# Two-layer trunk: gated state-space mixer, then gated sliding-window attention with sinks

A Trainium2 kernel in Tile, and a series of changes to it. Each change is traced through the code, then its result is given.

Weights stream in through `next_unit`, which loads two units ahead and splits each into a high and a low float32r part, so that `mac` and `out_unit` can form every product from three matmuls. The first layer runs eight groups of ten projection blocks; the dictionary `plan` fixes after which block the decay, `cb`, `tr`, `ymm`, `gate` and `norm` calls of a group are emitted, and the output units of the preceding group are interleaved with them. The second layer walks `B_ORDER`, and the list `pending` delays transposes, `attend`, `turn_p` and `pv` by a number of `tick` calls. Tile derives all semaphores from the tile accesses, and each tag's `bufs` decides how many tiles may be live. Layer norms follow both layers, and the last one writes `out`.

## The inputs

The reference program's inputs, by name, type and shape:

~~~text
x: float32 [1, 256, 2048]
positions: int32 [1, 256]
ln_g: float32 [2, 2048]
ln_b: float32 [2, 2048]
a_w_in: float32 [1, 2048, 10304]
a_conv_w: float32 [1, 4, 6144]
a_conv_b: float32 [1, 6144]
a_dt_bias: float32 [1, 64]
a_log: float32 [1, 64]
a_d: float32 [1, 64]
a_norm_w: float32 [1, 4096]
a_w_out: float32 [1, 4096, 2048]
kv_w: float32 [2048, 512]
kv_b: float32 [512]
b_w_in: float32 [1, 2048, 4096]
b_q_bias: float32 [1, 2048]
b_sinks: float32 [1, 32]
b_w_out: float32 [1, 2048, 2048]
~~~

## The kernel

This version passes the check below.

~~~python
import math
from contextlib import ExitStack
import concourse.bass as bass
import concourse.tile as tile
from concourse import mybir
from concourse._compat import with_exitstack
F32 = mybir.dt.float32
F32R = mybir.dt.float32r
I32 = mybir.dt.int32
AF = mybir.ActivationFunctionType
ALU = mybir.AluOpType
AX = mybir.AxisListType
P = 128
S = 256
D = 2048
KT = D // P
NG = 8
DI = 4096
KT2 = DI // P
NHD = 64
EPS = 1e-5
NR, NH, NL = 5, 4, 4
AHEAD = 2
TD, TS, CB0, TR0, Y0, CB1 = 5, 5, 8, 9, 10, 5
NORM_AT = 11
NFIRST = 2
FIRST = [(0, 2), (2, 4), (4, 6), (6, 9), (9, 12), (12, 16)]
ZPRI = 200
PRE = 1
CPRI = 0
OUT_AT = [[], [6, 7, 8, 9]] + [[3, 5, 7, 9]] * 5 + [[7]]
BLOCKS = list(range(10))
BLOCKS0 = [6, 7, 8, 9, 0, 1, 2, 3, 4, 5]
CB_AT, TR_AT, NSM = 3, 4, 7
B_ORDER = [("q", 0), ("g", 0), ("q", 1), ("g", 1), ("o", 0), ("q", 2), ("g", 2), ("o", 1),
           ("q", 3), ("g", 3), ("o", 2), ("o", 3)]
ALPHA = (2.0 * 2) ** 0.25
NEG = -1.0e30
TWO_PI = 2.0 * math.pi
CW1 = 6.28125
CW2 = 0.00193500518798828125
CW3 = TWO_PI - CW1 - CW2
ROUND = 12582912.0
QUANT = 1536.0
PC_CONV = 0
PC_D = PC_CONV + 48 * 5
PC_NW = PC_D + 32
PC_DTB = PC_NW + 32
PC_ALOG = PC_DTB + 1
PC_END = PC_ALOG + 1
@with_exitstack
def trunk(ctx: ExitStack, tc: tile.TileContext, A: dict, out: bass.AP, dbg=None):
    nc = tc.nc
    PSUM = bass.MemoryType.PSUM
    def pool(name, bufs=1, side=None, space=None, stack=ctx):
        kw = {"space": space} if space is not None else {}
        return stack.enter_context(
            tc.tile_pool(name=name, bufs=bufs, side=side, reuse_waits="tile", **kw)
        )
    cst = pool("cst")
    wp = pool("wp")
    mm_ps = pool("mm_ps", space=PSUM)
    ax_ps = pool("ax_ps", space=PSUM)
    dram = pool("dram", space=bass.MemoryType.DRAM)
    uid = [0]
    def nm(s):
        uid[0] += 1
        return f"{s}_{uid[0]}"
    def mm_tile():
        return mm_ps.tile([P, 512], F32, tag="mm", name=nm("mm"), bufs=4)
    def ax_tile():
        return ax_ps.tile([P, 512], F32, tag="ax", name=nm("ax"), bufs=4)
    cc = cst.tile([P, 896], F32, tag="cc", name="cc")
    ident = cc[:, 0:128]
    ones = cc[:, 128:256]
    mask_ssd = cc[:, 256:640]
    mask_a1 = cc[:, 640:896]
    mask_a0 = cc[:, 768:896]
    pc = cst.tile([P, PC_END], F32, tag="pc", name="pc")
    eps_t = cst.tile([P, 1], F32, tag="eps", name="eps_t")
    nc.gpsimd.memset(eps_t[:], EPS)
    class Unit:
        __slots__ = ("h", "l")
    def split_tiles(at):
        return [
            wp.tile([P, 2112], F32R, tag=tag, name=nm(tag), bufs=n)[:, at : at + 2048]
            for tag, n in (("wh", NH), ("wl", NL))
        ]
    def load_unit(src, at=0):
        u = Unit()
        hi, lo = split_tiles(at)
        raws = []
        for c in range(2):
            raw = wp.tile([P, 1024], F32, tag="wr", name=nm("wr"), bufs=NR)
            nc.sync.dma_start(raw[:], src[:, c * 1024 : (c + 1) * 1024])
            raws.append(raw)
        for c in range(2):
            sl = slice(c * 1024, (c + 1) * 1024)
            nc.scalar.activation(hi[:, sl], raws[c][:], AF.Copy)
            nc.vector.tensor_tensor(lo[:, sl], raws[c][:], hi[:, sl].bitcast(F32), ALU.subtract)
        u.h = hi
        u.l = lo
        return u
    def load_first(ss):
        us = [Unit() for _ in ss]
        for u in us:
            u.h, u.l = split_tiles(0)
        xraws = [
            ap.tile([P, 6, S], F32, tag="e", name=nm("xraw"), bufs=2),
            ap.tile([P, 6, S], F32, tag="e", name=nm("xraw"), bufs=2),
            ap.tile([P, 4, S], F32, tag="yz", name=nm("xraw"), bufs=1),
        ]
        for k0, k1 in FIRST:
            n = k1 - k0
            sl = slice(k0 * P, k1 * P)
            xraw = xraws[k0 // 6][:, k0 % 6 : k0 % 6 + n, :]
            for i, u in enumerate(us):
                raw = wp.tile([P, 1024], F32, tag="wr", name=nm("wr"), bufs=NR)[:, : n * P]
                nc.sync.dma_start(raw, ss[i][:, sl])
                if i == 0:
                    nc.sync.dma_start(xraw, A["xt"][:, k0:k1, :])
                nc.scalar.activation(u.h[:, sl], raw, AF.Copy)
                nc.vector.tensor_tensor(u.l[:, sl], raw, u.h[:, sl].bitcast(F32), ALU.subtract)
                if i == 0:
                    nc.scalar.activation(xH(k0, k1), xraw, AF.Copy)
                    nc.vector.tensor_tensor(xL(k0, k1), xraw, xH(k0, k1).bitcast(F32), ALU.subtract)
        return us
    srcs = [A["wdt"]]
    def wo_srcs(name, j):
        return [A[name][j * 4 + i] for i in range(4)]
    for g in range(NG):
        for b in range(10):
            srcs.append(A["wa"][g * 10 + b])
            if g > 0 and b in OUT_AT[g]:
                srcs.append(A["wo"][(g - 1) * 4 + OUT_AT[g].index(b)])
        if g > 0:
            srcs += [A["wo"][(g - 1) * 4 + i] for i in range(len(OUT_AT[g]), 4)]
    srcs += wo_srcs("wo", NG - 1) + [A["wkv"][i] for i in range(4)]
    shifted = set()
    for what, j in B_ORDER:
        if what == "g":
            shifted.update(range(len(srcs), len(srcs) + 4))
        srcs += wo_srcs({"q": "wq", "g": "wg", "o": "wb"}[what], j)
    units = []
    used = [0]
    def next_unit():
        if not units:
            units.extend(load_first(srcs[:NFIRST]))
            nc.sync.dma_start(pc[:], A["pc"])
        while len(units) < min(used[0] + 1 + AHEAD, len(srcs)):
            if len(units) == 5:
                nc.sync.dma_start(cc[:], A["cc"])
            if len(units) in (8, 9):
                i = len(units) - 8
                nc.sync.dma_start(xr[:, i, :], A["xk"][:, i, :])
                nc.scalar.activation(xr[:, i, :], xr[:, i, :], AF.Copy, scale=ALPHA)
            units.append(load_unit(srcs[len(units)], 16 if len(units) in shifted else 0))
        used[0] += 1
        return units[used[0] - 1]
    def mac(ps, ah, al, bh, bl, first, last):
        nc.tensor.matmul(ps, ah, bh, start=first, stop=False)
        nc.tensor.matmul(ps, ah, bl, start=False, stop=False)
        nc.tensor.matmul(ps, al, bh, start=False, stop=last)
    pending = []
    def later(n, fn):
        pending.append([n, fn])
    def tick():
        ready = []
        for it in list(pending):
            it[0] -= 1
            if it[0] <= 0:
                pending.remove(it)
                ready.append(it[1])
        for fn in ready:
            fn()
    def drain():
        while pending:
            tick()
    xp = pool("xp", side="right")
    xr = xp.tile([P, 2 * D + 120], F32, tag="xr", name="xr")[:, : 2 * D].rearrange("p (h d) -> p h d", h=2)
    a_stack = ExitStack()
    yp = pool("yp", stack=a_stack)
    w_stack = ExitStack()
    ap = pool("ap", stack=w_stack)
    class Split:
        def __init__(self, name, first, at0, at1):
            gap = (at1 - at0) % 256 // 4
            t = ap.tile([P, KT * S + 128], F32R, tag=name, name=name)
            a = at0 // 4
            b = a + first * S + gap
            self.first = first
            self.parts = [
                t[:, a : a + first * S].rearrange("p (k s) -> p k s", s=S),
                t[:, b : b + (KT - first) * S].rearrange("p (k s) -> p k s", s=S),
            ]
        def __call__(self, k0, k1):
            i = int(k0 >= self.first)
            assert i or k1 <= self.first
            o = self.first * i
            return self.parts[i][:, k0 - o : k1 - o, :]
    xH = Split("xH", 2, 0, 192)
    xL = Split("xL", 2, 64, 192)
    def out_unit(aH, aL, h, u, nb, first, rms=None):
        ps = mm_tile()
        hs = slice(h * P, (h + 1) * P)
        for k in range(4):
            ks = slice(k * 512, (k + 1) * 512)
            nc.tensor.matmul(ps[:], aH[:, k, hs], u.h[:, ks], start=k == 0, stop=False)
            nc.tensor.matmul(ps[:], aL[:, k, hs], u.h[:, ks], start=False, stop=False)
            nc.tensor.matmul(ps[:], aH[:, k, hs], u.l[:, ks], start=False, stop=k == 3)
        v = xr[:, h, nb * 512 : (nb + 1) * 512]
        if first:
            nc.vector.scalar_tensor_tensor(v, v, ALPHA, ps[:], ALU.mult, ALU.add)
        elif rms is not None:
            nc.vector.scalar_tensor_tensor(v, ps[:], rms[:, h : h + 1], v, ALU.mult, ALU.add)
        else:
            nc.vector.tensor_tensor(v, v, ps[:], ALU.add)
    def out_last(aH, aL, rms, stats, done):
        us = []
        for nb in range(4):
            us.append(next_unit())
            out_unit(aH, aL, 0, us[nb], nb, False, rms)
            stats(0, nb)
            if nb == 0:
                out_unit(aH, aL, 1, us[nb], nb, False, rms)
                stats(1, nb)
        done(0)
        for nb in range(1, 4):
            out_unit(aH, aL, 1, us[nb], nb, False, rms)
            stats(1, nb)
        done(1)
    def gemm_ws(us):
        pss = [mm_tile() for _ in us]
        for k0, k1 in FIRST:
            for ps, u in zip(pss, us):
                for k in range(k0, k1):
                    ks = slice(k * P, (k + 1) * P)
                    mac(
                        ps[:, :S], u.h[:, ks], u.l[:, ks], xH(k, k + 1)[:, 0, :], xL(k, k + 1)[:, 0, :],
                        k == 0, k == KT - 1,
                    )
        return pss
    dtx = ap.tile([P, 2, NHD], F32, tag="dtx", name="dtx")
    rtk = ap.tile([P, 2, 2 * NHD], F32, tag="rtk", name="rtk")
    rscr = dram.tile([P, S], F32, tag="rscr", name="rscr")
    def make_dt(ps):
        f = [ap.tile([P, S], F32, tag="sm", name=nm("f"), bufs=NSM) for _ in range(7)]
        u, e, rec, z, w, q, dt = [x[:] for x in f]
        nc.scalar.activation(u, ps[:, :S], AF.Identity, bias=pc[:, PC_DTB : PC_DTB + 1])
        nc.scalar.activation(e, u, AF.Abs)
        nc.scalar.activation(e, e, AF.Exp, scale=-1.0)
        aneg = ap.tile([P, 1], F32, tag="aneg", name="aneg")
        nc.scalar.activation(aneg[:], pc[:, PC_ALOG : PC_ALOG + 1], AF.Exp)
        nc.vector.tensor_scalar(aneg[:], aneg[:], -1.0, None, ALU.mult)
        nc.vector.tensor_scalar(rec, e, 2.0, None, ALU.add)
        nc.vector.reciprocal(rec, rec)
        nc.vector.tensor_tensor(z, e, rec, ALU.mult)
        nc.vector.tensor_tensor(w, z, z, ALU.mult)
        nc.vector.tensor_scalar(q, w, 1.0 / 15.0, None, ALU.mult)
        nc.vector.tensor_scalar(z, z, 2.0, None, ALU.mult)
        for d in (13.0, 11.0, 9.0, 7.0, 5.0, 3.0):
            nc.vector.scalar_tensor_tensor(q, q, 1.0 / d, w, ALU.add, ALU.mult)
        nc.vector.scalar_tensor_tensor(q, q, 1.0, z, ALU.add, ALU.mult)
        nc.vector.scalar_tensor_tensor(dt, u, 0.0, q, ALU.max, ALU.add)
        da, hi = e, rec
        nc.vector.tensor_scalar(da, dt, aneg[:], None, ALU.mult)
        nc.vector.tensor_scalar(hi, da, QUANT, None, ALU.add)
        nc.vector.tensor_scalar(hi, hi, QUANT, None, ALU.subtract)
        nc.vector.tensor_tensor(hi[64:128], da[64:128], hi[64:128], ALU.subtract)
        one = z
        nc.gpsimd.memset(one, 1.0)
        rc = w
        nc.vector.tensor_tensor_scan(rc, one, hi, 0.0, ALU.mult, ALU.add)
        nc.sync.dma_start(rscr[:], rc)
        return rc, dt, q
    def turn_dt(rc, dt, q):
        pt = ax_tile()
        for c in range(2):
            nc.tensor.transpose(pt[:, c * P : (c + 1) * P], rc[:, c * P : (c + 1) * P], ident)
            nc.tensor.transpose(
                pt[:, 256 + c * 64 : 320 + c * 64], dt[:64, c * P : (c + 1) * P], ident[:64, :64]
            )
        nc.scalar.copy(rtk[:], pt[:, :256].rearrange("p (c h) -> p c h", c=2))
        elo = q
        nc.scalar.activation(
            elo[:, :128].rearrange("p (c h) -> p c h", c=2), rtk[:, :, 64:128], AF.Exp, scale=-1.0
        )
        nc.vector.tensor_tensor(
            dtx[:], pt[:, 256:384].rearrange("p (c h) -> p c h", c=2),
            elo[:, :128].rearrange("p (c h) -> p c h", c=2), ALU.mult,
        )
    def conv_silu(ps, t, dst):
        def w(i):
            c = PC_CONV + t * 5 + i
            return pc[:, c : c + 1]
        a = ap.tile([P, S], F32, tag="cv", name=nm("cv"), bufs=3)
        with tc.high_priority(CPRI):
            nc.scalar.activation(a[:], ps[:, :S], AF.Identity, scale=w(3), bias=w(4))
            for sft in (1, 2, 3):
                nc.vector.scalar_tensor_tensor(
                    a[:, sft:], ps[:, : S - sft], w(3 - sft), a[:, sft:], ALU.mult, ALU.add
                )
        nc.scalar.activation(dst, a[:], AF.Tanh)
        nc.vector.scalar_tensor_tensor(dst, dst, 1.0, a[:], ALU.add, ALU.mult)
    rbs = {}
    es = {}
    def load_decay(g, hf):
        rb = ap.tile([P, 2, 4, S], F32, tag="rb", name=nm("rb"), bufs=1)
        h0 = g * 8 + hf * 4
        for part in range(2):
            nc.sync.dma_start(
                rb[:, part, :, :],
                rscr[part * 64 + h0 : part * 64 + h0 + 4, :]
                .rearrange("h q -> (h q)").partition_broadcast(P)
                .rearrange("p (h q) -> p h q", h=4),
            )
        rbs[g, hf] = rb
    def sum_decay(g, hf):
        rb = rbs[g, hf]
        h0 = g * 8 + hf * 4
        e = ap.tile([P, 4, 384], F32, tag="e", name=nm("e"), bufs=2)
        for h in range(4):
            nc.vector.scalar_tensor_tensor(
                e[:, h, :256], rb[:, 0, h, :], rtk[:, 0, h0 + h : h0 + h + 1], rb[:, 1, h, :],
                ALU.subtract, ALU.add,
            )
            nc.vector.scalar_tensor_tensor(
                e[:, h, 256:], rb[:, 0, h, 128:], rtk[:, 1, h0 + h : h0 + h + 1], rb[:, 1, h, 128:],
                ALU.subtract, ALU.add,
            )
        nc.vector.tensor_scalar(e[:], e[:], 80.0, None, ALU.min)
        es[g, hf] = e
    def exp_decay(g, hf):
        e = es[g, hf]
        nc.scalar.activation(e[:], e[:], AF.Exp)
    class G:
        pass
    gs = [G() for _ in range(NG)]
    def in_b(g, ps):
        gs[g].bt = ap.tile([P, S], F32, tag="bt", name=nm("bt"), bufs=1)
        conv_silu(ps, g * 6, gs[g].bt[:])
    def in_c(g, ps):
        gs[g].ct = ap.tile([P, S], F32, tag="ct", name=nm("ct"), bufs=1)
        conv_silu(ps, g * 6 + 1, gs[g].ct[:])
    def in_xs(g, i, ps):
        xs = ap.tile([P, S], F32, tag="sm", name=nm("xs"), bufs=NSM)
        conv_silu(ps, g * 6 + 2 + i, xs[:])
        gs[g].__dict__.setdefault("xs", {})[i] = xs
    def in_z(g, i, ps):
        z = ap.tile([P, S], F32, tag="zz", name=nm("z"), bufs=4)
        with tc.high_priority(ZPRI):
            nc.scalar.activation(z[:], ps[:, :S], AF.Tanh, scale=0.5)
            nc.vector.scalar_tensor_tensor(z[:], z[:], 1.0, ps[:, :S], ALU.add, ALU.mult)
        gs[g].__dict__.setdefault("z", {})[i] = z
    def cb(g):
        st = gs[g]
        cbm = ap.tile([P, 384], F32, tag="cbm", name=nm("cbm"), bufs=1)
        ps = ax_tile()
        nc.tensor.matmul(ps[:, :256], st.bt[:, :128], st.ct[:], start=True, stop=True)
        nc.tensor.matmul(ps[:, 256:384], st.bt[:, 128:], st.ct[:, 128:], start=True, stop=True)
        nc.vector.tensor_tensor(cbm[:], ps[:, :384], mask_ssd, ALU.mult)
        for hf in range(2):
            e = es[g, hf]
            nc.vector.tensor_tensor(
                e[:], e[:], cbm[:].unsqueeze(1).to_broadcast([P, 4, 384]), ALU.mult
            )
    def tr(g, i):
        st = gs[g]
        ps = ax_tile()
        for c in range(2):
            nc.tensor.transpose(
                ps[:, c * P : (c + 1) * P], st.xs[i][:, c * P : (c + 1) * P], ident
            )
        xd = ap.tile([P, 2, 2, 64], F32, tag="xd", name=nm("xd"), bufs=4)
        hh = g * 8 + 2 * i
        nc.vector.tensor_tensor(
            xd[:], ps[:, :256].rearrange("p (c h d) -> p c h d", c=2, h=2),
            dtx[:, :, hh : hh + 2].unsqueeze(3).to_broadcast([P, 2, 2, 64]), ALU.mult,
        )
        st.__dict__.setdefault("xd", {})[i] = xd
    def ymm(g, i):
        st = gs[g]
        if i == 0:
            st.yz = ap.tile([P, 4, S], F32, tag="yz", name=nm("yz"), bufs=1)
        ps = ax_tile()
        xd = st.xd[i]
        for c in range(2):
            cols = slice(c * 128, 256)
            for r in range(2):
                e = es[g, i // 2][:, 2 * (i % 2) + r, :]
                nc.tensor.matmul(
                    ps[64 * r : 64 * r + 64, cols], xd[:, c, r, :], e[:, 256:] if c else e[:, :256],
                    start=c == 0, stop=c == 1,
                )
        col = PC_D + g * 4 + i
        nc.vector.scalar_tensor_tensor(
            st.yz[:, i, :], st.xs[i][:], pc[:, col : col + 1], ps[:, :256], ALU.mult, ALU.add
        )
    def gate(g, i):
        st = gs[g]
        v = st.yz[:, i, :]
        nc.gpsimd.tensor_tensor(v, v, st.z[i][:], ALU.mult)
        q = ap.tile([P, S], F32, tag="sm", name=nm("sq"), bufs=NSM)
        nc.gpsimd.tensor_tensor(q[:], v, v, ALU.mult)
        if i == 0:
            st.ss = q
        else:
            nc.gpsimd.tensor_tensor(st.ss[:], st.ss[:], q[:], ALU.add)
        if i == 0:
            st.y = (
                yp.tile([P, 4, S], F32R, tag="yH", name=nm("yH"), bufs=2),
                yp.tile([P, 4, S], F32R, tag="yL", name=nm("yL"), bufs=2),
            )
        yH, yL = st.y
        c = PC_NW + g * 4 + i
        nc.scalar.activation(yH[:, i, :], v, AF.Copy, scale=pc[:, c : c + 1])
        nc.vector.scalar_tensor_tensor(
            yL[:, i, :], v, pc[:, c : c + 1], yH[:, i, :].bitcast(F32), ALU.mult, ALU.subtract
        )
    def norm(g):
        st = gs[g]
        ps = ax_tile()
        for h in range(2):
            nc.tensor.matmul(
                ps[:, h : h + 1], st.ss[:, h * P : (h + 1) * P], ones[:, 0:1], start=True, stop=True
            )
        r = yp.tile([P, 32], F32, tag="rms", name=nm("r"), bufs=2)[:, :2]
        nc.scalar.activation(r, ps[:, :2], AF.Ln, scale=1.0 / 2048.0, bias=eps_t[:])
        nc.scalar.activation(r, r, AF.Exp, scale=-0.5)
        st.rms = r
    def group(g):
        for b in range(10):
            if g == 0 and b < NFIRST - 1:
                ps = first_ps[b + 1]
            else:
                ps = gemm_ws([next_unit()])[0]
            k = BLOCKS0[b] if g == 0 else BLOCKS[b]
            if k >= 6:
                in_z(g, k - 6, ps)
            elif k >= 2:
                in_xs(g, k - 2, ps)
            else:
                (in_b, in_c)[k](g, ps)
            for fn, *a in plan.pop(10 * g + b, ()):
                fn(*a)
            if b in OUT_AT[g]:
                out_units(g - 1, [OUT_AT[g].index(b)])
        if g == NG - 1:
            out_units(g - 1, [1])
            last = [it for t in sorted(plan) for it in plan[t]]
            for fn, *a in last[:-1]:
                fn(*a)
            out_units(g - 1, [2])
            fn, *a = last[-1]
            fn(*a)
            out_units(g - 1, [3])
        elif g > 0:
            out_units(g - 1, range(len(OUT_AT[g]), 4))
    def out_units(g, nbs):
        for nb in nbs:
            u = next_unit()
            for h in range(2):
                out_unit(*gs[g].y, h, u, nb, False, gs[g].rms)
    first_ps = gemm_ws([next_unit() for _ in range(NFIRST)])
    for c0, c1 in ((PC_CONV, PC_CONV + 240), (PC_NW, PC_NW + 32)):
        nc.vector.tensor_scalar(pc[:, c0:c1], pc[:, c0:c1], 0.5, None, ALU.mult)
    with tc.high_priority():
        dts = make_dt(first_ps[0])
        load_decay(0, 0)
    cs = cst.tile([P, 2, 8], F32, tag="cs", name="cs")
    sn = cst.tile([P, 2, 8], F32, tag="sn", name="sn")
    def rotary():
        posi = ap.tile([P, 2], I32, tag="posi", name="posi")
        tc.keep_in_program_order(nc.gpsimd.dma_start(posi[:], A["pos"]))
        inv = ap.tile([P, 8], F32, tag="inv", name="inv")
        tc.keep_in_program_order(nc.gpsimd.dma_start(inv[:], A["inv"]))
        posf = ap.tile([P, 2], F32, tag="posf", name="posf")
        nc.vector.tensor_copy(posf[:], posi[:])
        ang = ap.tile([P, 2, 8], F32, tag="ang", name="ang")
        nn = ap.tile([P, 2, 8], F32, tag="nn", name="nn")
        for h in range(2):
            nc.vector.tensor_scalar(ang[:, h, :], inv[:], posf[:, h : h + 1], None, ALU.mult)
        nc.vector.tensor_scalar(nn[:], ang[:], 1.0 / TWO_PI, None, ALU.mult)
        nc.vector.tensor_scalar(nn[:], nn[:], ROUND, None, ALU.add)
        nc.vector.tensor_scalar(nn[:], nn[:], ROUND, None, ALU.subtract)
        for c in (CW1, CW2, CW3):
            nc.vector.scalar_tensor_tensor(ang[:], nn[:], -c, ang[:], ALU.mult, ALU.add)
        nc.scalar.activation(sn[:], ang[:], AF.Sin)
        sh = ap.tile([P, 2, 8], F32, tag="sh", name="sh")
        nc.scalar.activation(sh[:], ang[:], AF.Sin, scale=0.5)
        nc.vector.tensor_tensor(sh[:], sh[:], sh[:], ALU.mult)
        nc.vector.tensor_scalar(cs[:], sh[:], -2.0, 1.0, ALU.mult, ALU.add)
    plan = {}
    def at(t, fn, *a):
        plan.setdefault(t, []).append((fn, *a))
    at(35, rotary)
    for g in range(NG):
        t = 10 * g
        n = 1 if g == 0 else 0
        if g == 0:
            at(TD, turn_dt, *dts)
            at(TS, sum_decay, 0, 0)
            at(TS, load_decay, 0, 1)
            at(TS + 1, sum_decay, 0, 1)
            at(TS + 1, exp_decay, 0, 0)
            at(TS + 1, exp_decay, 0, 1)
            pos = dict(cb=CB0, tr=TR0, z=0, norm=Y0 + 5)
        elif g == 1:
            at(Y0, load_decay, 1, 0)
            at(Y0 + 2, sum_decay, 1, 0)
            at(Y0 + 2, load_decay, 1, 1)
            at(Y0 + 4, sum_decay, 1, 1)
            at(Y0 + 5, exp_decay, 1, 0)
            at(Y0 + 5, exp_decay, 1, 1)
            pos = dict(z=6, cb=CB1, tr=5, norm=11)
        else:
            at(t - 5, load_decay, g, 0)
            at(t - 3, sum_decay, g, 0)
            at(t - 3, load_decay, g, 1)
            at(t - 1, sum_decay, g, 1)
            at(t, exp_decay, g, 0)
            at(t, exp_decay, g, 1)
            pos = dict(z=6, cb=CB_AT, tr=TR_AT, norm=NORM_AT)
        at(t + pos["cb"], cb, g)
        at(t + pos["tr"], tr, g, 0)
        at(t + pos["tr"], tr, g, 1)
        for k in range(2):
            for i in (2 * k, 2 * k + 1):
                at(t + pos["tr"] + 2 + 2 * k, ymm, g, i)
            if k == 0:
                at(t + pos["tr"] + 2, tr, g, 2)
                at(t + pos["tr"] + 2, tr, g, 3)
        for i in range(4):
            at(t + max(pos["tr"] + 2 + 2 * (i // 2), pos["z"] + i), gate, g, i)
        at(t + pos["norm"], norm, g)
    for g in range(NG):
        group(g)
    w_stack.close()
    x1_stack = ExitStack()
    x1s = pool("x1s", side="right", stack=x1_stack)
    x1H = x1s.tile([P, KT, S], F32R, tag="x1H", name="x1H")
    x1L = x1s.tile([P, KT, S], F32R, tag="x1L", name="x1L")
    def norm_stats(st, h, nb):
        nc.vector.bn_stats(st[:, h, nb, :], xr[:, h, nb * 512 : (nb + 1) * 512])
    def norm_scale(lp, st, h):
        mv = lp.tile([P, 2], F32, tag="mv", name=nm("mv"), bufs=2)
        nc.vector.bn_aggr(mv[:], st[:, h, :, :])
        rs = lp.tile([P, 1], F32, tag="rs", name=nm("rs"), bufs=2)
        nc.scalar.activation(rs[:], mv[:, 1:2], AF.Ln, bias=eps_t[:])
        nc.scalar.activation(rs[:], rs[:], AF.Exp, scale=-0.5)
        return mv, rs
    with ExitStack() as s2:
        lp = pool("lp", stack=s2)
        gb = lp.tile([P, 2, D], F32, tag="gb", name="gb1")
        nc.gpsimd.dma_start(gb[:, 0, :], A["lng"][0].partition_broadcast(P))
        nc.gpsimd.dma_start(gb[:, 1, :], A["lnb"][0].partition_broadcast(P))
        st1 = lp.tile([P, 2, 4, 6], F32, tag="st", name="st1")
        def done1(h):
            mv, rs = norm_scale(lp, st1, h)
            for c in range(4):
                sl = slice(c * 512, (c + 1) * 512)
                t = lp.tile([P, 512], F32, tag="t", name=nm("t"), bufs=2)
                nc.vector.scalar_tensor_tensor(
                    t[:], xr[:, h, sl], mv[:, 0:1], gb[:, 0, sl], ALU.subtract, ALU.mult
                )
                nc.vector.scalar_tensor_tensor(
                    xr[:, h, sl], t[:], rs[:], gb[:, 1, sl], ALU.mult, ALU.add
                )
                ps = ax_tile()
                for k in range(4):
                    nc.tensor.transpose(
                        ps[:, k * P : (k + 1) * P], xr[:, h, c * 512 + k * P : c * 512 + (k + 1) * P], ident
                    )
                dst = (slice(None), slice(c * 4, c * 4 + 4), slice(h * P, (h + 1) * P))
                psv = ps[:].rearrange("p (k t) -> p k t", k=4)
                nc.scalar.activation(x1H[dst], psv, AF.Copy)
                nc.vector.tensor_tensor(x1L[dst], psv, x1H[dst].bitcast(F32), ALU.subtract)
        if PRE:
            tc.keep_in_program_order(nc.scalar.preload_act_table_set("natural_log_exp_and_others"))
        out_last(*gs[NG - 1].y, gs[NG - 1].rms, lambda h, nb: norm_stats(st1, h, nb), done1)
    a_stack.close()
    bp = pool("bp")
    snk = bp.tile([P, 64], F32, tag="snk", name="snk")[:, :32]
    nc.gpsimd.dma_start(snk, A["snk"].partition_broadcast(P))
    def bias_row(src):
        t = bp.tile([P, 512], F32, tag="bias", name=nm("bias"), bufs=2)
        nc.gpsimd.dma_start(t[:], src.partition_broadcast(P))
        return t
    def rope(v, h, n):
        c = cs[:, h : h + 1, :].to_broadcast([P, n, 8])
        s = sn[:, h : h + 1, :].to_broadcast([P, n, 8])
        t = bp.tile([P, 4, 8, 8], F32, tag="rt", name=nm("rt"), bufs=1)
        x1, x2 = v[:, :, 0:8], v[:, :, 8:16]
        a, b, d, e = [t[:, i, :n, :] for i in range(4)]
        nc.vector.tensor_tensor(a, x1, c, ALU.mult)
        nc.vector.tensor_tensor(b, x2, s, ALU.mult)
        nc.vector.tensor_tensor(d, x2, c, ALU.mult)
        nc.vector.tensor_tensor(e, x1, s, ALU.mult)
        nc.vector.tensor_tensor(x1, a, b, ALU.subtract)
        nc.vector.tensor_tensor(x2, d, e, ALU.add)
    def x_stat(ps, h, u, ui):
        for k in range(4):
            kk = ui * 4 + k
            ks = slice(k * 512, (k + 1) * 512)
            hs = slice(h * P, (h + 1) * P)
            nc.tensor.matmul(ps[:], x1H[:, kk, hs], u.h[:, ks], start=kk == 0, stop=False)
            nc.tensor.matmul(ps[:], x1L[:, kk, hs], u.h[:, ks], start=False, stop=False)
            nc.tensor.matmul(ps[:], x1H[:, kk, hs], u.l[:, ks], start=False, stop=kk == KT - 1)
    kT = bp.tile([P, 4, S], F32, tag="kT", name="kT")
    vt = bp.tile([P, 2, S], F32, tag="vt", name="vt")
    kvb = bias_row(A["kvb"])
    kv_u = []
    for h in range(2):
        ps = mm_tile()
        for ui in range(4):
            if h == 0:
                kv_u.append(next_unit())
            x_stat(ps, h, kv_u[ui], ui)
        kd = bp.tile([P, 4, 2, 64], F32, tag="qt", name=nm("kd"), bufs=2)
        nc.vector.tensor_tensor(
            kd[:, :, 0, :], ps[:, :256].rearrange("p (j d) -> p j d", j=4),
            kvb[:, :256].rearrange("p (j d) -> p j d", j=4), ALU.add,
        )
        nc.vector.tensor_tensor(vt[:, h, :], ps[:, 256:], kvb[:, 256:], ALU.add)
        rope(kd[:, :, 0, :], h, 4)
        nc.gpsimd.tensor_copy(kd[:, :, 1, :], kd[:, :, 0, :])
        def ktr(h=h, kd=kd):
            pt = ax_tile()
            for j in range(4):
                nc.tensor.transpose(
                    pt[:, j * P : (j + 1) * P], kd[:, j, :, :].rearrange("p a d -> p (a d)"), ident
                )
            nc.scalar.copy(kT[:, :, h * P : (h + 1) * P], pt[:].rearrange("p (j t) -> p j t", j=4))
        later(2, ktr)
    qT = {}
    sg = {}
    os_ = {}
    def q_block(j):
        pss = [mm_tile(), mm_tile()]
        qb = bias_row(A["qb"][j * 512 : (j + 1) * 512])
        for ui in range(4):
            u = next_unit()
            for h in range(2):
                x_stat(pss[h], h, u, ui)
            tick()
        for h in range(2):
            qt = bp.tile([P, 8, 64], F32, tag="qt", name=nm("qt"), bufs=2)
            qf = qt[:].rearrange("p a d -> p (a d)")
            nc.vector.tensor_tensor(qf, pss[h][:], qb[:], ALU.add)
            rope(qt[:], h, 8)
            def qtr(h=h, qf=qf):
                pt = ax_tile()
                for p_ in range(4):
                    nc.tensor.transpose(
                        pt[:, p_ * P : (p_ + 1) * P], qf[:, p_ * P : (p_ + 1) * P], ident
                    )
                q2 = bp.tile([P, 4, P], F32, tag="qT", name=nm("qT"), bufs=2)
                nc.scalar.activation(
                    q2[:], pt[:].rearrange("p (a t) -> p a t", a=4), AF.Copy, scale=0.125
                )
                qT[j, h] = q2
            later(1, qtr)
    def gate_block(j):
        t = bp.tile([P, 4, S], F32, tag="sg", name=nm("sg"), bufs=2)
        sg[j] = t
        for p_ in range(4):
            u = next_unit()
            ps = mm_tile()
            for k in range(KT):
                ks = slice(k * P, (k + 1) * P)
                mac(ps[:, :S], u.h[:, ks], u.l[:, ks], x1H[:, k, :], x1L[:, k, :], k == 0, k == KT - 1)
            tick()
            nc.scalar.activation(t[:, p_, :], ps[:, :S], AF.Tanh, scale=0.5)
            nc.vector.scalar_tensor_tensor(
                t[:, p_, :], t[:, p_, :], 1.0, ps[:, :S], ALU.add, ALU.mult
            )
    def attend(j, h):
        nk = P * (h + 1)
        q2 = qT[j, h]
        p = bp.tile([P, 8, nk], F32, tag=f"p{h}", name=nm("p"), bufs=1)
        mask = mask_a1 if h else mask_a0
        per = 512 // nk
        for b in range(0, 4, per):
            pss = [ax_tile(), ax_tile()]
            for i in range(per):
                for par in range(2):
                    rows = slice(64 * par, 64 * par + 64)
                    nc.tensor.matmul(
                        pss[par][:, i * nk : (i + 1) * nk], q2[rows, b + i, :], kT[rows, j, :nk],
                        start=True, stop=True,
                    )
            for par in range(2):
                nc.vector.tensor_tensor(
                    p[:, par * 4 + b : par * 4 + b + per, :],
                    pss[par][:].rearrange("p (a k) -> p a k", a=per),
                    mask.unsqueeze(1).to_broadcast([P, per, nk]), ALU.add,
                )
        sk = snk[:, j * 8 : j * 8 + 8]
        sm = bp.tile([P, 8, 8], F32, tag="sm", name=nm("sm"), bufs=2)
        mx, ng, rs, es, ri = [sm[:, i, :] for i in range(5)]
        nc.vector.tensor_reduce(mx, p[:], AX.X, ALU.max)
        nc.vector.tensor_tensor(mx, mx, sk, ALU.max)
        nc.vector.tensor_scalar(ng, mx, -1.0, None, ALU.mult)
        nc.vector.tensor_tensor(es, sk, ng, ALU.add)
        nc.scalar.activation(es, es, AF.Exp)
        for r in range(8):
            nc.scalar.activation(
                p[:, r, :], p[:, r, :], AF.Exp, bias=ng[:, r : r + 1], accum_out=rs[:, r : r + 1]
            )
        nc.vector.tensor_tensor(rs, rs, es, ALU.add)
        nc.vector.reciprocal(ri, rs)
        nc.vector.tensor_tensor(p[:], p[:], ri.unsqueeze(2).to_broadcast([P, 8, nk]), ALU.mult)
        pts = {}
        def turn_p():
            for kc in range(h + 1):
                for par in range(2):
                    pt = ax_tile()
                    for a in range(4):
                        nc.tensor.transpose(
                            pt[:, a * P : (a + 1) * P], p[:, par * 4 + a, kc * P : (kc + 1) * P], ident
                        )
                    t = bp.tile([P, 512], F32, tag="pt", name=nm("pt"), bufs=4)
                    if par:
                        nc.scalar.copy(t[:], pt[:])
                    else:
                        nc.vector.tensor_copy(t[:], pt[:])
                    pts[kc, par] = t
        def pv():
            ov = ax_tile()
            for kc in range(h + 1):
                for par in range(2):
                    nc.tensor.matmul(
                        ov[64 * par : 64 * par + 64, :], vt[:, kc, j * 64 : j * 64 + 64], pts[kc, par][:],
                        start=kc == 0, stop=kc == h,
                    )
            o = bp.tile([P, 4, P], F32, tag="o", name=nm("o"), bufs=1)
            hs = slice(h * P, (h + 1) * P)
            nc.vector.scalar_tensor_tensor(
                o[:], ov[:].rearrange("p (a t) -> p a t", a=4), 0.5, sg[j][:, :, hs], ALU.mult, ALU.mult
            )
            if j not in os_:
                os_[j] = (
                    bp.tile([P, 4, S], F32R, tag="oH", name=nm("oH"), bufs=2),
                    bp.tile([P, 4, S], F32R, tag="oL", name=nm("oL"), bufs=2),
                )
            oH, oL = os_[j]
            nc.scalar.activation(oH[:, :, hs], o[:], AF.Copy)
            nc.vector.tensor_tensor(oL[:, :, hs], o[:], oH[:, :, hs].bitcast(F32), ALU.subtract)
        last = j == 3
        later(3 if last else 3 + h, turn_p)
        later(4 if last else 4 + h, pv)
    for what, j in B_ORDER[:-1]:
        if what == "q":
            q_block(j)
            for h in range(2):
                later(2 + h, lambda j=j, h=h: attend(j, h))
        elif what == "g":
            gate_block(j)
        else:
            for nb in range(4):
                u = next_unit()
                for h in range(2):
                    out_unit(*os_[j], h, u, nb, j == 0)
                tick()
    drain()
    x1_stack.close()
    gp = pool("gp", side="right")
    gb2 = [gp.tile([P, D], F32, tag=f"gb{i}", name=f"gb2_{i}") for i in range(2)]
    nc.gpsimd.dma_start(gb2[0][:], A["lng"][1].partition_broadcast(P))
    nc.gpsimd.dma_start(gb2[1][:], A["lnb"][1].partition_broadcast(P))
    st2 = bp.tile([P, 2, 4, 6], F32, tag="st", name="st2")
    def done2(h):
        mv, rs = norm_scale(bp, st2, h)
        if h:
            dg = bp.tile([P, P], F32, tag="dg", name="dg")
            pss = [ax_tile(), ax_tile()]
            for c in range(2):
                sl = slice(c * 512, (c + 1) * 512)
                nc.tensor.matmul(pss[c][:], ones[0:1, :], gb2[1][0:1, sl], start=True, stop=False)
            nc.scalar.activation(dg[:], ident, AF.Copy, scale=rs[:])
            for c in range(4):
                sl = slice(c * 512, (c + 1) * 512)
                v = xr[:, h, sl]
                o = out[h * P : (h + 1) * P, sl]
                t = bp.tile([P, 512], F32, tag="pt", name=nm("t"), bufs=4)
                nc.vector.scalar_tensor_tensor(
                    t[:], v, mv[:, 0:1], gb2[0][:, sl], ALU.subtract, ALU.mult
                )
                if c < 2:
                    nc.tensor.matmul(pss[c][:], dg[:], t[:], start=False, stop=True)
                    nc.scalar.copy(v, pss[c][:])
                    nc.scalar.dma_start(o, v)
                else:
                    nc.vector.scalar_tensor_tensor(v, t[:], rs[:], gb2[1][:, sl], ALU.mult, ALU.add)
                    nc.sync.dma_start(o, v)
            return
        for c in range(4):
            sl = slice(c * 512, (c + 1) * 512)
            v = xr[:, h, sl]
            t = bp.tile([P, 512], F32, tag="pt", name=nm("t"), bufs=4)
            nc.vector.scalar_tensor_tensor(
                t[:], v, mv[:, 0:1], gb2[0][:, sl], ALU.subtract, ALU.mult
            )
            nc.scalar.activation(t[:], t[:], AF.Copy, scale=rs[:])
            nc.gpsimd.tensor_tensor(v, t[:], gb2[1][:, sl], ALU.add)
            nc.sync.dma_start(out[h * P : (h + 1) * P, sl], v)
    if PRE:
        tc.keep_in_program_order(nc.scalar.preload_act_table_set("natural_log_exp_and_others"))
    out_last(*os_[3], None, lambda h, nb: norm_stats(st2, h, nb), done2)
def _layout(inputs):
    import numpy as np
    f = {k: np.asarray(v) for k, v in inputs.items()}
    c = np.ascontiguousarray
    a = {}
    x = f["x"][0]
    a["xt"] = c(x.T.reshape(KT, P, S).transpose(1, 0, 2))
    a["xk"] = c(x.reshape(2, P, D).transpose(1, 0, 2))
    def wstat(w):
        k, n = w.shape
        return c(w.reshape(k // P, P, n // P, P).transpose(2, 1, 0, 3).reshape(n // P, P, k))
    def xstat(w, per, n):
        k, m = w.shape
        return c(
            w.reshape(k // (per * P), per, P, m // n, n).transpose(3, 0, 2, 1, 4).reshape(-1, P, per * n)
        )
    w = f["a_w_in"][0]
    o_xs, o_b, o_c, o_dt = DI, 2 * DI, 2 * DI + 1024, 2 * DI + 2048
    order = []
    for g in range(NG):
        blk = [o_b + g * P, o_c + g * P]
        blk += [o_xs + g * 512 + i * P for i in range(4)]
        blk += [g * 512 + i * P for i in range(4)]
        order += [blk[k] for k in (BLOCKS0 if g == 0 else BLOCKS)]
    cols = np.concatenate([np.arange(s, s + P) for s in order])
    a["wa"] = wstat(w[:, cols])
    a["wdt"] = wstat(np.concatenate([w[:, o_dt:], w[:, o_dt:]], 1))[0]
    conv = np.concatenate([f["a_conv_w"][0], f["a_conv_b"]], 0)
    corder = []
    for g in range(NG):
        corder += [o_b - DI + g * P, o_c - DI + g * P] + [g * 512 + i * P for i in range(4)]
    cv = np.stack([conv[:, s : s + P] for s in corder], 0).transpose(2, 0, 1).reshape(P, 240)
    dsk = np.repeat(f["a_d"][0], 64).reshape(32, P).T
    nw = f["a_norm_w"][0].reshape(32, P).T
    two = lambda v: np.concatenate([v, v])[:, None]
    a["pc"] = c(np.concatenate([cv, dsk, nw, two(f["a_dt_bias"][0]), two(f["a_log"][0])], 1))
    wo = f["a_w_out"][0]
    a["wo"] = xstat(wo, 4, 512).reshape(4, NG, P, 2048).transpose(1, 0, 2, 3).reshape(32, P, 2048)
    a["lng"], a["lnb"] = f["ln_g"], f["ln_b"]
    a["wkv"] = xstat(f["kv_w"], 4, 512)
    a["kvb"] = f["kv_b"]
    wi = f["b_w_in"][0]
    a["wq"] = xstat(wi[:, :D], 4, 512)
    a["wg"] = wstat(wi[:, D:])
    a["qb"] = f["b_q_bias"][0]
    a["snk"] = f["b_sinks"][0].reshape(4, 4, 2).transpose(0, 2, 1).reshape(32)
    wb = f["b_w_out"][0]
    a["wb"] = xstat(wb, 4, 512).reshape(4, 4, P, 2048).transpose(1, 0, 2, 3).reshape(16, P, 2048)
    a["pos"] = c(f["positions"][0].reshape(2, P).T)
    inv = (np.float64(500000.0) ** (-np.arange(0, 16, 2) / 16.0)).astype(np.float32)
    a["inv"] = np.tile(inv[None], (P, 1))
    i = np.arange(P)
    cc = np.zeros((P, 896), np.float32)
    cc[:, 0:128] = np.eye(P)
    cc[:, 128:256] = 1.0
    tri = (i[None, :] >= i[:, None]).astype(np.float32)
    cc[:, 256:384] = tri
    cc[:, 384:512] = 1.0
    cc[:, 512:640] = tri
    cc[:, 640:768] = np.where(i[None, :] > i[:, None], 0.0, NEG)
    cc[:, 768:896] = np.where(i[None, :] <= i[:, None], 0.0, NEG)
    a["cc"] = cc
    return {k: c(v) for k, v in a.items()}
def kernel(**inputs):
    import concourse.bacc as _bacc
    import concourse.tile as _tile
    from concourse import mybir as _mybir
    from concourse.bass_utils import run_bass_kernel_spmd as _run
    nc = _bacc.Bacc("TRN2", target_bir_lowering=False, num_devices=1)
    arrays, args = {}, {}
    for name, a in _layout(inputs).items():
        arrays[f"in_{name}"] = a
        args[name] = nc.dram_tensor(
            f"in_{name}", a.shape, _mybir.dt.from_np(a.dtype), kind="ExternalInput"
        ).ap()
    out = nc.dram_tensor("out_0", (S, D), _mybir.dt.float32, kind="ExternalOutput").ap()
    with _tile.TileContext(nc) as tc:
        trunk(tc, args, out)
    r = _run(nc, [arrays], core_ids=[0])
    return r.results[0]["out_0"].reshape(1, S, D)
~~~

## The check

Each version is built for the chip and then run in the instruction-level simulator with its race detector on. The run must end, and the outputs must be finite and agree with the reference within bounds. A version can fail by a data race (a PSUM bank conflict among them), a semaphore race, a deadlock, NaN or inf, wrong values, a read of memory that it has not written, or a refusal by the build. The simulator fills memory that was never written with NaN and refuses most reads of bytes that still belong to an earlier tile. Tile gives a tile its slot at its first write; tiles of one tag take their slots in the order in which the code first writes them, while other ready work may be reordered; a deadlock over slots is found when the kernel is built.

## Change 1, to the kernel above

~~~diff
--- before.py
+++ after.py
@@ -747,8 +747,10 @@
             nc.scalar.activation(oH[:, :, hs], o[:], AF.Copy)
             nc.vector.tensor_tensor(oL[:, :, hs], o[:], oH[:, :, hs].bitcast(F32), ALU.subtract)
         last = j == 3
-        later(3 if last else 3 + h, turn_p)
-        later(4 if last else 4 + h, pv)
+        later(3, turn_p)
+        later(4 if last or h else 6, pv)
+        if h == 0:
+            later(1 if last else 3, lambda: attend(j, 1))
     for what, j in B_ORDER[:-1]:
         if what == "q":
             q_block(j)
~~~

The change makes `attend(j, 0)` queue a call of `attend(j, 1)`, and alters the delays of `turn_p` and `pv`, while the loop's own `later` calls stay. Two things are to be checked: whether each `p1` tile's last read in `turn_p` can issue before the next `p1` tile's first write needs the slot, and whether `attend(j, 1)` is queued exactly once per `j`.

The tag `p1` has `bufs=1`. Counting ticks from the end of `q_block(0)`, the loop runs `attend(0, 0)` at tick 2 and `attend(0, 1)` at tick 3. The latter writes a `p1` tile whose reader, `turn_p`, is due at tick 6. The added line makes `attend(0, 0)` queue another `attend(0, 1)` for tick 5, ahead of that `turn_p`.

At tick 5, `nk` is 256 and `per` is 2, so the second call writes scores into four `ax` tiles, which are all four slots. Their only reader is the mask `tensor_tensor`, which writes the new `p` and needs the `p1` slot. That slot stays with the tile of tick 3 until `turn_p` transposes it. `turn_p` needs `pt = ax_tile()`, which is written after the four score tiles in code order, and none of those slots can be freed. The circle is closed.

For the queueing, the loop's `later(2 + h, ...)` and the new `later(1 if last else 3, ...)` each queue `attend(j, 1)`. It is called twice per `j`, and the second call starts the deadlock at `j` = 0.

Verdict: it deadlocks.

Result: the version deadlocked.

~~~text
DeadlockException: Deadlock detected!
Tile p_1083_8425 (needed by I-8432, InstTensorTensor from kernel.py::693) is waiting for a slot of tag 'p1' of pool 'bp' (bufs=1); all of that tag's slots are held by p_1061_8276.
Tile ax_1093_8493 (needed by I-8494, InstMatmult from kernel.py::719) is waiting for a slot of tag 'ax' of pool 'ax_ps' (bufs=4); all of that tag's slots are held by ax_1084_8426, ax_1085_8427, ax_1086_8434, ax_1087_8435.
Tile wh_1194_9137 (needed by I-9143, InstActivation from kernel.py::99) is waiting for a slot of tag 'wh' of pool 'wp' (bufs=4); all of that tag's slots are held by wh_1148_8829, wh_1159_8924, wh_1164_8985, wh_1180_9071.
[cut]
~~~

## Change 2, to the kernel above

~~~diff
--- before.py
+++ after.py
@@ -447,13 +447,10 @@
                 out_units(g - 1, [OUT_AT[g].index(b)])
         if g == NG - 1:
             out_units(g - 1, [1])
-            last = [it for t in sorted(plan) for it in plan[t]]
-            for fn, *a in last[:-1]:
-                fn(*a)
-            out_units(g - 1, [2])
-            fn, *a = last[-1]
-            fn(*a)
-            out_units(g - 1, [3])
+            out_units(g - 1, [2, 3])
+            for t in sorted(plan):
+                for fn, *a in plan[t]:
+                    fn(*a)
         elif g > 0:
             out_units(g - 1, range(len(OUT_AT[g]), 4))
     def out_units(g, nbs):
~~~

The change has the last group run output units 2 and 3 of the previous group first, and then every call still left in `plan`. Two things are to be checked: whether `gs[NG - 1].rms` and everything else left in `plan` is produced before `out_last` and `w_stack.close()`, and whether `out_units` still takes its units from `next_unit` in the order of `srcs`.

`plan.pop(10 * g + b, ())` empties every key up to 79 during the blocks. For group 7, `t` is 70: `cb` stands at 73, `tr` at 74 and 76, `ymm` at 76 and 78, the gates at 76 to 79 and `norm` at 81. So `plan` holds only `norm(7)` when the blocks end, and the new loop emits it after unit 3, still inside `group(7)`. It reads `st.ss` from `ap` and sets `st.rms` from `yp`. Both `w_stack.close()` and the call of `out_last` stand after the loop over `group(g)`, so they follow it. The tag `rms` has two slots: group 6's tile, written at key 71 and read by units 2 and 3, and the one that group 5 left after its last output unit in group 6.

For group 7, `OUT_AT` is `[7]`, so `srcs` places output unit 0 after block 7 and units 1, 2 and 3 after block 9. The calls `[1]` and `[2, 3]` take them in that order. `norm` calls no `next_unit`, so moving it shifts no unit, and `out_last` receives the four that follow.

Verdict: it passes the check.

Result: the version passed the check.

## Change 3, on top of change 2

~~~diff
--- before.py
+++ after.py
@@ -21,17 +21,16 @@
 EPS = 1e-5
 NR, NH, NL = 5, 4, 4
 AHEAD = 2
-TD, TS, CB0, TR0, Y0, CB1 = 5, 5, 8, 9, 10, 5
-NORM_AT = 11
+TD, TS, CB0 = 5, 5, 8
 NFIRST = 2
 FIRST = [(0, 2), (2, 4), (4, 6), (6, 9), (9, 12), (12, 16)]
 ZPRI = 200
 PRE = 1
 CPRI = 0
-OUT_AT = [[], [6, 7, 8, 9]] + [[3, 5, 7, 9]] * 5 + [[7]]
+OUT_AT = [[], [6, 7, 8, 9]] + [[4, 6, 8, 9]] * 5 + [[7]]
 BLOCKS = list(range(10))
 BLOCKS0 = [6, 7, 8, 9, 0, 1, 2, 3, 4, 5]
-CB_AT, TR_AT, NSM = 3, 4, 7
+CB_AT, TR_AT, Y_AT, NSM = 4, 7, 9, 7
 B_ORDER = [("q", 0), ("g", 0), ("q", 1), ("g", 1), ("o", 0), ("q", 2), ("g", 2), ("o", 1),
            ("q", 3), ("g", 3), ("o", 2), ("o", 3)]
 ALPHA = (2.0 * 2) ** 0.25
@@ -364,38 +363,46 @@
             nc.vector.tensor_tensor(
                 e[:], e[:], cbm[:].unsqueeze(1).to_broadcast([P, 4, 384]), ALU.mult
             )
-    def tr(g, i):
+    def tr(g):
         st = gs[g]
-        ps = ax_tile()
-        for c in range(2):
-            nc.tensor.transpose(
-                ps[:, c * P : (c + 1) * P], st.xs[i][:, c * P : (c + 1) * P], ident
-            )
-        xd = ap.tile([P, 2, 2, 64], F32, tag="xd", name=nm("xd"), bufs=4)
-        hh = g * 8 + 2 * i
-        nc.vector.tensor_tensor(
-            xd[:], ps[:, :256].rearrange("p (c h d) -> p c h d", c=2, h=2),
-            dtx[:, :, hh : hh + 2].unsqueeze(3).to_broadcast([P, 2, 2, 64]), ALU.mult,
-        )
-        st.__dict__.setdefault("xd", {})[i] = xd
-    def ymm(g, i):
+        st.xd = {}
+        for k in range(2):
+            ps = ax_tile()
+            for i in (2 * k, 2 * k + 1):
+                for c in range(2):
+                    o = (i % 2) * S + c * P
+                    nc.tensor.transpose(ps[:, o : o + P], st.xs[i][:, c * P : (c + 1) * P], ident)
+            for i in (2 * k, 2 * k + 1):
+                o = (i % 2) * S
+                xd = ap.tile([P, 2, 2, 64], F32, tag="xd", name=nm("xd"), bufs=4)
+                hh = g * 8 + 2 * i
+                nc.vector.tensor_tensor(
+                    xd[:], ps[:, o : o + S].rearrange("p (c h d) -> p c h d", c=2, h=2),
+                    dtx[:, :, hh : hh + 2].unsqueeze(3).to_broadcast([P, 2, 2, 64]), ALU.mult,
+                )
+                st.xd[i] = xd
+    def ymm(g):
         st = gs[g]
-        if i == 0:
-            st.yz = ap.tile([P, 4, S], F32, tag="yz", name=nm("yz"), bufs=1)
-        ps = ax_tile()
-        xd = st.xd[i]
-        for c in range(2):
-            cols = slice(c * 128, 256)
-            for r in range(2):
-                e = es[g, i // 2][:, 2 * (i % 2) + r, :]
-                nc.tensor.matmul(
-                    ps[64 * r : 64 * r + 64, cols], xd[:, c, r, :], e[:, 256:] if c else e[:, :256],
-                    start=c == 0, stop=c == 1,
-                )
-        col = PC_D + g * 4 + i
-        nc.vector.scalar_tensor_tensor(
-            st.yz[:, i, :], st.xs[i][:], pc[:, col : col + 1], ps[:, :256], ALU.mult, ALU.add
-        )
+        st.yz = ap.tile([P, 4, S], F32, tag="yz", name=nm("yz"), bufs=1)
+        for k in range(2):
+            ps = ax_tile()
+            for i in (2 * k, 2 * k + 1):
+                o = (i % 2) * S
+                xd = st.xd[i]
+                for c in range(2):
+                    cols = slice(o + c * P, o + S)
+                    for r in range(2):
+                        e = es[g, i // 2][:, 2 * (i % 2) + r, :]
+                        nc.tensor.matmul(
+                            ps[64 * r : 64 * r + 64, cols], xd[:, c, r, :], e[:, 256:] if c else e[:, :256],
+                            start=c == 0, stop=c == 1,
+                        )
+            for i in (2 * k, 2 * k + 1):
+                o = (i % 2) * S
+                col = PC_D + g * 4 + i
+                nc.vector.scalar_tensor_tensor(
+                    st.yz[:, i, :], st.xs[i][:], pc[:, col : col + 1], ps[:, o : o + S], ALU.mult, ALU.add
+                )
     def gate(g, i):
         st = gs[g]
         v = st.yz[:, i, :]
@@ -493,7 +500,6 @@
     at(35, rotary)
     for g in range(NG):
         t = 10 * g
-        n = 1 if g == 0 else 0
         if g == 0:
             at(TD, turn_dt, *dts)
             at(TS, sum_decay, 0, 0)
@@ -501,34 +507,28 @@
             at(TS + 1, sum_decay, 0, 1)
             at(TS + 1, exp_decay, 0, 0)
             at(TS + 1, exp_decay, 0, 1)
-            pos = dict(cb=CB0, tr=TR0, z=0, norm=Y0 + 5)
+            pos = dict(cb=CB0, tr=12, y=13, norm=16)
         elif g == 1:
-            at(Y0, load_decay, 1, 0)
-            at(Y0 + 2, sum_decay, 1, 0)
-            at(Y0 + 2, load_decay, 1, 1)
-            at(Y0 + 4, sum_decay, 1, 1)
-            at(Y0 + 5, exp_decay, 1, 0)
-            at(Y0 + 5, exp_decay, 1, 1)
-            pos = dict(z=6, cb=CB1, tr=5, norm=11)
+            at(10, load_decay, 1, 0)
+            at(13, sum_decay, 1, 0)
+            at(13, load_decay, 1, 1)
+            at(15, sum_decay, 1, 1)
+            at(15, exp_decay, 1, 0)
+            at(15, exp_decay, 1, 1)
+            pos = dict(cb=6, tr=TR_AT, y=Y_AT, norm=10 + CB_AT)
         else:
             at(t - 5, load_decay, g, 0)
-            at(t - 3, sum_decay, g, 0)
-            at(t - 3, load_decay, g, 1)
-            at(t - 1, sum_decay, g, 1)
-            at(t, exp_decay, g, 0)
-            at(t, exp_decay, g, 1)
-            pos = dict(z=6, cb=CB_AT, tr=TR_AT, norm=NORM_AT)
+            at(t - 1, sum_decay, g, 0)
+            at(t - 1, load_decay, g, 1)
+            at(t + 1, sum_decay, g, 1)
+            at(t + 2, exp_decay, g, 0)
+            at(t + 2, exp_decay, g, 1)
+            pos = dict(cb=CB_AT, tr=TR_AT, y=Y_AT, norm=10 + CB_AT)
         at(t + pos["cb"], cb, g)
-        at(t + pos["tr"], tr, g, 0)
-        at(t + pos["tr"], tr, g, 1)
-        for k in range(2):
-            for i in (2 * k, 2 * k + 1):
-                at(t + pos["tr"] + 2 + 2 * k, ymm, g, i)
-            if k == 0:
-                at(t + pos["tr"] + 2, tr, g, 2)
-                at(t + pos["tr"] + 2, tr, g, 3)
+        at(t + pos["tr"], tr, g)
+        at(t + pos["y"], ymm, g)
         for i in range(4):
-            at(t + max(pos["tr"] + 2 + 2 * (i // 2), pos["z"] + i), gate, g, i)
+            at(t + pos["y"], gate, g, i)
         at(t + pos["norm"], norm, g)
     for g in range(NG):
         group(g)
~~~

The change merges the per-block `tr` and `ymm` into one call per group, packs two blocks into each PSUM tile, and reschedules `plan` and `OUT_AT`. Two things are to be checked: whether each `start=True` matmul in `ymm` meets no unfinished accumulation in its bank and quadrants, and whether every `e`, `rb`, `sm` and `zz` tile is last read before its slot's next first write.

Block `i` takes columns from `(i % 2) * S`, so a pair fills one bank's 512 columns. For each `i` the order is `c` 0 with `r` 0 and 1, then `c` 1 with both. `r` selects partitions 0 to 63 or 64 to 127, so the two starts touch different quadrants. The second block's starts follow both stops of the first, and two matmuls into one bank of a tile get queue order. The Trainium skill (PSUM — Partial Sum Buffer) says a starting matmul clears written bits over the bank in the quadrants that it writes, while data stays. The first block has nothing left to add, so its sums survive until `scalar_tensor_tensor` reads them.

`ymm(g)` and the gates stand ahead of `sum_decay(g + 1, 0)` in the same key's list, so both `e` tiles are read first. Each `sum_decay` precedes the next `load_decay`, which needs the single `rb` slot. At key 13, four old `xs`, two new ones and `ss` fill the seven `sm` slots, and `ymm(0)` has read the four before further `sq` tiles. Gates read `zz` at key 13 or `t + 9`; the next `in_z` comes at 16 or `t + 16`.

Verdict: it passes the check.

Result: the version passed the check.

## Change 4, on top of change 3

~~~diff
--- before.py
+++ after.py
@@ -744,13 +744,14 @@
             nc.scalar.activation(oH[:, :, hs], o[:], AF.Copy)
             nc.vector.tensor_tensor(oL[:, :, hs], o[:], oH[:, :, hs].bitcast(F32), ALU.subtract)
         last = j == 3
-        later(3 if last else 3 + h, turn_p)
-        later(4 if last else 4 + h, pv)
+        later(3, turn_p)
+        later(4 if last or h else 6, pv)
+        if h == 0:
+            later(1 if last else 3, lambda: attend(j, 1))
     for what, j in B_ORDER[:-1]:
         if what == "q":
             q_block(j)
-            for h in range(2):
-                later(2 + h, lambda j=j, h=h: attend(j, h))
+            later(2, lambda j=j: attend(j, 0))
         elif what == "g":
             gate_block(j)
         else:
~~~

The change queues `attend(j, 1)` from inside `attend(j, 0)` instead of from the loop, and alters the delays of `turn_p` and `pv`. Two things are to be checked: whether `pv` for `h == 0` is emitted before `turn_p` for `h == 1` needs all four `pt` slots, and whether both halves of `os_[j]` are written before `out_unit` reads them.

Count ticks from the end of `q_block(j)`. For `j` below 3, `attend(j, 0)` runs at 2, its `turn_p` and then `attend(j, 1)` at 5, and both `pv` for `h == 0` and `turn_p` for `h == 1` at 8. `tick` calls ready entries in list order; that `pv` was appended at tick 2 and that `turn_p` at tick 5, so `pv` comes first. For `j` = 3 the two meet at tick 6, appended at ticks 2 and 3, again `pv` first. The two `pt` tiles of `h == 0` therefore have their reader emitted before the four of `h == 1` claim all four slots.

Each block of `B_ORDER[:-1]` has four ticks, so the `q` blocks end at total ticks 4, 12, 24 and 36. `pv` for `h == 1` runs at 13, 21, 33 and 43. The output blocks 0, 1 and 2 begin after ticks 16, 28 and 40, and `os_[3]` is read by `out_last` after `drain()`. Both halves are written in each case. A `p1` tile is transposed at ticks 12, 20, 32 and 42, and its successors start at 17, 29 and 39.

Verdict: it passes the check.

Result: the version passed the check.

## Change 5, on top of change 3

~~~diff
--- before.py
+++ after.py
@@ -744,8 +744,10 @@
             nc.scalar.activation(oH[:, :, hs], o[:], AF.Copy)
             nc.vector.tensor_tensor(oL[:, :, hs], o[:], oH[:, :, hs].bitcast(F32), ALU.subtract)
         last = j == 3
-        later(3 if last else 3 + h, turn_p)
-        later(4 if last else 4 + h, pv)
+        later(3, turn_p)
+        later(4 if last or h else 6, pv)
+        if h == 0:
+            later(1 if last else 3, lambda: attend(j, 1))
     for what, j in B_ORDER[:-1]:
         if what == "q":
             q_block(j)
~~~

The change adds to `attend` a queued call of `attend(j, 1)` when `h == 0` and sets new delays for `turn_p` and `pv`, leaving the loop after `q_block` as it was. Two things are to be checked: whether the two queueing places together call `attend(j, 1)` once per `j`, and whether successive `p1` and `ax` tiles can always obtain their slots.

The loop after `q_block(j)` still queues `attend(j, 0)` with delay 2 and `attend(j, 1)` with delay 3. The new branch for `h == 0` queues `attend(j, 1)` once more, for `j` below 3 with delay 3 from tick 2. For `j` = 0 it is called at ticks 3 and 5 after the block's end, which is twice.

The call at tick 3 takes the only `p1` slot, and its `turn_p`, with delay 3, is emitted at tick 6. The call at tick 5 comes before that in code order. Its loop over `b` in 0 and 2 makes two `pss` tiles each time, so its scores occupy the four `ax` slots. Emptying them is the work of the mask `tensor_tensor`, which must first write the second `p1` tile. That write waits for the first `p1` tile, whose last readers are the transposes of the `turn_p` at tick 6. Those transposes need a fifth `ax` tile, and tiles of a tag are first written in code order, so they cannot pass the four. `p1` waits for `ax` and `ax` waits for `p1`, so neither can proceed.

Verdict: it deadlocks.

Result: the version deadlocked.

~~~text
DeadlockException: Deadlock detected!
Tile p_1051_8393 (needed by I-8400, InstTensorTensor from kernel.py::690) is waiting for a slot of tag 'p1' of pool 'bp' (bufs=1); all of that tag's slots are held by p_1029_8244.
Tile ax_1061_8461 (needed by I-8462, InstMatmult from kernel.py::716) is waiting for a slot of tag 'ax' of pool 'ax_ps' (bufs=4); all of that tag's slots are held by ax_1052_8394, ax_1053_8395, ax_1054_8402, ax_1055_8403.
Tile wh_1162_9105 (needed by I-9111, InstActivation from kernel.py::98) is waiting for a slot of tag 'wh' of pool 'wp' (bufs=4); all of that tag's slots are held by wh_1116_8797, wh_1127_8892, wh_1132_8953, wh_1148_9039.
[cut]
~~~

## Change 6, on top of change 3

~~~diff
--- before.py
+++ after.py
@@ -35,6 +35,7 @@
            ("q", 3), ("g", 3), ("o", 2), ("o", 3)]
 ALPHA = (2.0 * 2) ** 0.25
 NEG = -1.0e30
+BIG = math.exp(80.0)
 TWO_PI = 2.0 * math.pi
 CW1 = 6.28125
 CW2 = 0.00193500518798828125
@@ -270,7 +271,9 @@
         nc.gpsimd.memset(one, 1.0)
         rc = w
         nc.vector.tensor_tensor_scan(rc, one, hi, 0.0, ALU.mult, ALU.add)
-        nc.sync.dma_start(rscr[:], rc)
+        nc.sync.dma_start(rscr[0:64, :], rc[:64])
+        nc.scalar.activation(hi[64:128], rc[64:128], AF.Exp)
+        nc.sync.dma_start(rscr[64:128, :], hi[64:128])
         return rc, dt, q
     def turn_dt(rc, dt, q):
         pt = ax_tile()
@@ -744,13 +747,14 @@
             nc.scalar.activation(oH[:, :, hs], o[:], AF.Copy)
             nc.vector.tensor_tensor(oL[:, :, hs], o[:], oH[:, :, hs].bitcast(F32), ALU.subtract)
         last = j == 3
-        later(3 if last else 3 + h, turn_p)
-        later(4 if last else 4 + h, pv)
+        later(3, turn_p)
+        later(4 if last or h else 6, pv)
+        if h == 0:
+            later(1 if last else 3, lambda: attend(j, 1))
     for what, j in B_ORDER[:-1]:
         if what == "q":
             q_block(j)
-            for h in range(2):
-                later(2 + h, lambda j=j, h=h: attend(j, h))
+            later(2, lambda j=j: attend(j, 0))
         elif what == "g":
             gate_block(j)
         else:
~~~

The change stores `Exp` of the lower half of `rc` in rows 64 to 127 of `rscr`, defines `BIG`, and chains `attend(j, 1)` from `attend(j, 0)`. Two things are to be checked: whether those rows hold the quantity that `sum_decay` adds through `rb[:, 1]`, and whether `pt` slots are free when `turn_p` for `h == 1` needs them.

`hi` rounds `da` by adding and subtracting 1536, where neighbouring fp32 values are 2^-13 apart, so rows 64 to 127 hold remainders of at most 2^-14. Their running sums over 256 tokens stay within 1/64 of zero. `rc[64:128]` is this small logarithm, and the changed lines store its `Exp`, a number near 1, in `rscr`. `load_decay` copies those rows to `rb[:, 1]`, and `sum_decay` still uses `ALU.add` on them before `exp_decay` exponentiates the sum. The exponent is too large by about 1, so every unmasked `e` is about 2.7 times too large. `turn_dt` still reads the plain `rc`, so `dtx` does not compensate.

`ymm` adds the skip term `st.xs[i][:]` times its `pc` column to the enlarged matmul sum. Only one of the two terms has grown, so the scale from `norm` cannot cancel it, and the error reaches `out`. `BIG` is not used.

For the `pt` slots, `pv` for `h == 0` and `turn_p` for `h == 1` fall on the same tick, and `pv` was appended earlier. The two older tiles are read before four new ones are needed. The first layer's values are wrong.

Verdict: it gives wrong values.

Result: the version gave wrong values.

~~~text
output 0 (1, 256, 2048): relative error 2.993e-01 (under 2e-2 is asked for); farthest at (0, 156, 1109): -0.6233786940574646 for 0.9319942593574524
~~~

## Change 7, on top of change 3

~~~diff
--- before.py
+++ after.py
@@ -749,8 +749,7 @@
     for what, j in B_ORDER[:-1]:
         if what == "q":
             q_block(j)
-            for h in range(2):
-                later(2 + h, lambda j=j, h=h: attend(j, h))
+            later(2, lambda j=j: attend(j, 0))
         elif what == "g":
             gate_block(j)
         else:
~~~

The change replaces the loop that queued `attend(j, h)` for both values of `h` with one `later` call for `attend(j, 0)`. Two things are to be checked: whether both column halves of `oH` and `oL` in `os_[j]` are written before `out_unit` reads them, and whether each `qT` slot is released before the next block's `qtr` writes it.

`pv` writes `oH` and `oL` only at `hs = slice(h * P, (h + 1) * P)`, and `pv` is queued only by `attend`. With `attend(j, 0)` as the sole call, columns 0 to 127 of each tile are written and columns 128 to 255 never are. The block `("o", 0)` then calls `out_unit(*os_[j], h, u, nb, j == 0)` for both values of `h`. For `h` = 1 its first matmul reads `aH[:, k, hs]` with `hs` covering 128 to 255 of `oH`. `bp` was opened after `w_stack.close()` and `a_stack.close()`, so it reuses space in which tiles of the closed pools lay, `xH` and `xL` being such tiles of `ap`. The unwritten half of `oH` still belongs to an earlier tile, and the read is refused. `oL` has the same gap, but its matmul comes second.

For `qT`, `bufs` is 2. `attend(j, 0)` reads `qT[j, 0]` one tick after `qtr`, and `qT[j, 1]` has no reader, so its own write is its last access. The next block's `qtr` comes at least eight ticks after that write, and both slots are free. The missing half of `oH` decides, and on a chip it would corrupt tokens 128 to 255.

Verdict: it reads memory that it has not written, or goes out of bounds.

Result: the version read memory that it had not written, or went out of bounds.

~~~text
RuntimeError: Attempt to read data for sbuf tensor oH_1051_8398 (id: 859) accessed memory that's potentially conflicting with
  - xL_84 (line 187, id: 11)
~~~
